# A change to a kernel

A Trainium2 kernel in raw Bass. Each change is traced through the code before it is run; then its result is given, and at the end why.

## The inputs

From the reference program:

~~~python
D_MODEL = 1024
BATCH = 1
SEQ = 256
DEPTH = 2
DEC_BATCH = 8
DEC_SEQ = 4
PAST_LEN = 256
PAGE_SIZE = 128
HEAD_DIM = 64
BLK = 128
ROPE_THETA = 10000.0
LN_EPS = 1e-5
RMS_EPS = 1e-6
TINY = 1e-30
ALPHA = (2 * DEPTH) ** 0.25
BETA = (8 * DEPTH) ** -0.25
N_EVEN = (DEPTH + 1) // 2
N_ODD = DEPTH // 2
HG_HEADS = 8
HG_DK = 64
HG_DV = 64
HG_CHUNK = 64
NSA_HEADS = 8
NSA_KV_HEADS = 2
NSA_GROUP = NSA_HEADS // NSA_KV_HEADS
CMP_BLOCK = 32
SEL_BLOCK = 64
SEL_RATIO = SEL_BLOCK // CMP_BLOCK
SEL_TOPN = 8
SEL_FORCE = 1e4
NSA_WINDOW = 512
EVEN_SPLITS = (HG_HEADS * HG_DK, HG_HEADS * HG_DK, HG_HEADS * HG_DV, HG_HEADS * HG_DV,
               NSA_HEADS * HEAD_DIM, 2 * NSA_KV_HEADS * HEAD_DIM, 2 * NSA_KV_HEADS * HEAD_DIM,
               2 * NSA_KV_HEADS * HEAD_DIM, 3 * NSA_HEADS)
EVEN_IN = sum(EVEN_SPLITS)
EVEN_MIX = HG_HEADS * HG_DV + NSA_HEADS * HEAD_DIM
DIL_HEADS = 16
DIL_CONFIGS = ((128, 1), (512, 4), (2048, 16))
DIL_MAX_WINDOW = 2048
PEER_HEADS = 8
~~~

The reference program's inputs, by name, type and shape:

~~~text
x_prompt: float32 [1, 256, 1024]
x_sample: float32 [8, 4, 1024]
state_hgrn: float32 [1, 8, 8, 64, 64]
cache_cmp_kv: float32 [1, 20, 128, 2, 2, 64]
cache_slc_kv: float32 [1, 20, 128, 2, 2, 64]
cache_win_kv: float32 [1, 8, 256, 2, 2, 64]
cache_dil_kv: float32 [1, 8, 256, 2, 16, 64]
page_table: int32 [8, 2]
hg_gamma: float32 [3, 512]
even_w_in: float32 [1, 1024, 3352]
even_w_out: float32 [1, 1024, 1024]
hg_norm_g: float32 [1, 512]
nsa_cmp_pe: float32 [1, 32, 2, 64]
odd_w_in: float32 [1, 1024, 3072]
odd_w_out: float32 [1, 1024, 1024]
ln_mix_g: float32 [2, 1024]
ln_mix_b: float32 [2, 1024]
peer_w_q: float32 [2, 1024, 2048]
peer_sub_keys: float32 [2, 8, 2, 128, 128]
peer_u: float32 [2, 16384, 1024]
peer_v: float32 [2, 16384, 1024]
ln_ffn_g: float32 [2, 1024]
ln_ffn_b: float32 [2, 1024]
~~~

## The kernel

This version passes the check below. Parts that the changes do not touch are left out, as marked.

~~~python
from contextlib import ExitStack
import numpy as np
import concourse.bass as bass
from concourse import mybir
F32 = mybir.dt.float32
U32 = mybir.dt.uint32
I32 = mybir.dt.int32
ALU = mybir.AluOpType
ACT = mybir.ActivationFunctionType
AX = mybir.AxisListType.X
D = 1024
KC = D // 128
SEQ = 256
DEC_B, DEC_T = 8, 4
NS = DEC_B * DEC_T
PAST = 256
PAGE = 128
NPG = PAST // PAGE
NTOK = SEQ + NS
ROWS = (128, 128, NS)
TILES = len(ROWS)
# ... lines 22 to 24 left out
HD = 64
SCALE = HD ** -0.5
HG = 8
KV, GR = 2, 4
NBLK = PAST // 32
# ... lines 30 to 34 left out
PH, PK, NK = 8, 16, 128
# ... lines 36 to 42 left out
TOP = 229344
W_OUT_AT = TOP - 4 * (KC // 2) * 2 * D
LEVELS = (1, 2, 4, 8, 16, 32, 64)
V0, G0, Q0, CMP0, SLC0, WIN0, GATE0, EVEN_ROWS = 0, 512, 1024, 1536, 1792, 2048, 2304, 2328
def shape_constants():
# ... lines 48 to 84 left out
    parts = dict(
        ident=np.eye(128), cos=cos, sin=sin, causal=causal, dil_mask=dil_mask, dil_count=dil_count,
# ... lines 87 to 90 left out
    at, cols = {}, []
# ... lines 92 to 94 left out
        at[name] = (n, a.shape[1:])
        cols.append(a.reshape(128, -1))
    s, t = p[:, None], p[None, :]
    levels = [s == t] + [(s // (2 * m) == t // (2 * m)) & (s // m % 2 == 0) & (t // m % 2 == 1) for m in LEVELS]
    return np.concatenate(cols, 1), at, np.stack(levels, 1).astype(np.uint32)
CONST, CONST_AT, LEVEL_MASKS = shape_constants()
class Steps:
    def __init__(self, k, eng, name):
        self.sem, self.eng, self.n = k.sem(name), eng, 0
    def __call__(self, ins):
        self.n += 1
        ins.then_inc(self.sem, 1)
        self.eng.wait_ge(self.sem, self.n)
class Core:
    def __init__(self, nc, ctx):
        self.nc, self.ctx, self.serial, self.stage_sems = nc, ctx, 0, []
        self.stored, self.n_stored = nc.alloc_semaphore("stored"), 0
        self.side, self.side_set, self.side_sems, self.side_taken, self.hold_side_set = False, 0, {}, [], False
# ... lines 113 to 115 left out
        self.const = self.sbuf("const", list(CONST.shape))
        self.ps = ctx.enter_context(nc.psum_tensor("ps", [128, 8, 512], F32))
    def sem(self, name, role=None):
        if self.side and role:
            key = (role, self.side_set)
            if key not in self.side_sems:
                self.side_sems[key] = self.nc.alloc_semaphore(f"side{self.side_set}_{role}")
                self.stage_sems.append(self.side_sems[key])
            self.side_taken.append(self.side_sems[key])
            return self.side_sems[key]
# ... lines 126 to 129 left out
    def store(self, sp, dst, src):
        self.n_stored += 1
        sp.dma_start(dst, src).then_inc(self.stored, 16)
# ... lines 133 to 144 left out
        self.dve_steps.sem = self.sem("dve_steps")
# ... lines 146 to 149 left out
    def sbuf(self, name, shape, dt=F32, ctx=None):
        self.serial += 1
        return (ctx or self.ctx).enter_context(self.nc.sbuf_tensor(f"{name}_{self.serial}", shape, dt))
    def c(self, name):
        n, shape = CONST_AT[name]
        size = int(np.prod(shape))
        flat = self.const[:, n:n + size]
        if len(shape) == 2:
            return flat.rearrange("p (a b) -> p a b", b=shape[1])
        return flat
    def bank(self, b):
        return self.ps[:, b, :]
def bc(ap, axis, n):
    ap = ap.unsqueeze(axis)
    shape = list(ap.shape)
    shape[axis] = n
    return ap.broadcast_to(shape)
COL0 = (NS, NS + 128, 0)
# ... lines 168 to 174 stand in the diff
        @block.sync
        def _(sp):
# ... lines 177 to 182 stand in the diff
        self.ticks, self.parts, self.sems, self.done = ticks, {}, k.take_side_sems(), []
        self.weights = [weight] * ticks
    def on(self, engine):
        def keep(part):
            self.parts[engine] = part
        return keep
    def run(self, name, eng):
        count = 0
        if name in self.parts:
            for _ in self.parts[name](eng):
                count += 1
                yield
            assert count == self.ticks, (count, self.ticks)
        else:
            for _ in range(self.ticks):
                yield
def wait_all(eng, done):
    for sem, n in done:
        eng.wait_ge(sem, n)
def alone(k, *stages, scalar=None, following=(), loads=None):
    with k.nc.Block() as block:
        @block.tensor
        def _(pe):
            for stage in stages:
                for _ in stage.run("tensor", pe):
                    pass
        @block.vector
        def _(dve):
            for stage in stages:
                for _ in stage.run("vector", dve):
                    pass
        @block.scalar
        def _(act):
            for stage in scalar or stages:
                for _ in stage.run("scalar", act):
                    pass
        @block.gpsimd
        def _(pool):
            for stage in stages:
                if "gpsimd" in stage.parts:
                    stage.parts["gpsimd"](pool)
        @block.sync
        def _(sp):
            for part in ("early loads", "sync"):
                for stage in loads or stages:
                    if part in stage.parts:
                        stage.parts[part](sp)
            for stage in following:
                stage.parts.pop("early loads")(sp)
ALL_BANKS = tuple(range(8))
SIDE_BANKS = tuple(range(2, 8))
def transposes(k, name, groups, banks=ALL_BANKS, loads=(), early=False, after=(), by=("vector", "scalar")):
    nc, nb = k.nc, len(banks)
    turned, v_out, s_out, loaded = [k.sem(name, n) for n in ("turned", "v_out", "s_out", "loaded")]
    ident, n_by = k.c("ident"), len(by)
    stage = Stage(k, len(groups) + 1, 0.9)
    stage.read = [(turned, len(groups))]
    sizes = [(srcs[0].shape[0], int(np.prod(srcs[0].shape[1:]))) for srcs, _ in groups]
    copies = {"vector": (v_out, nc.vector.tensor_copy), "scalar": (s_out, nc.scalar.copy)}
    outs = [copies[engine] for engine in by]
    stage.done = [(outs[side][0], len(range(side, len(groups), n_by))) for side in range(n_by)]
    def out_view(i):
        (rows, width), (srcs, dst) = sizes[i], groups[i]
# ... lines 246 to 250 left out
    def _(sp):
        for dst, src in loads:
            sp.dma_start(dst, src).then_inc(loaded, 16)
    @stage.on("tensor")
    def _(pe):
        if loads:
            pe.wait_ge(loaded, 16 * len(loads))
        wait_all(pe, after)
        for i, (srcs, dst) in enumerate(groups):
            rows, width = sizes[i]
            j = i - nb
            if j >= 0:
                pe.wait_ge(outs[j % n_by][0], j // n_by + 1)
# ... lines 264 to 268 left out
    def take_out(eng, side):
        done, copy = outs[side]
        yield
        for i in range(len(groups)):
            if i % n_by == side:
                eng.wait_ge(turned, i + 1)
                copy(groups[i][1], out_view(i)).then_inc(done, 1)
            yield
    for side, engine in enumerate(by):
        stage.on(engine)(lambda eng, side=side: take_out(eng, side))
    return stage
def transpose_x(k, name, tiles=(0, 1, 2), banks=ALL_BANKS, after=(), by=("vector", "scalar")):
    groups = []
    for t in tiles:
        for c in range(0, KC, 4):
# ... lines 284 to 296 stand in the diff
    for j in range(len(widths)):
        for half in range(2):
            for t in tiles:
                ticks += [[("multiply", j, half, t, sub)] for sub in range(2)]
        for t in tiles:
            ticks[-1].append(("leave", jobs.index((j, t))))
    stage = Stage(k, len(ticks), 1.0)
    def load(sp, i):
        j, half = loads[i]
# ... lines 306 to 308 left out
    def _(sp):
        for i in range(slots):
            load(sp, i)
    @stage.on("sync")
    def _(sp):
        for i in range(slots, len(loads)):
            sp.wait_ge(half_done, n_t * (i - slots + 1))
            load(sp, i)
    @stage.on("tensor")
    def _(pe):
        for tick in ticks:
            for what, *rest in tick:
                if what == "multiply":
                    j, half, t, sub = rest
                    i, load = jobs.index((j, t)), 2 * j + half
# ... lines 324 to 330 stand in the diff
                                                start=(half == 0 and c == 0), stop=(half == 1 and c == 3))
                    if sub == 1:
                        last.then_inc(half_done, 1)
            yield
# ... lines 335 to 348 stand in the diff
    w_v = w.rearrange("(c p) n -> p c n", p=128)
    landed = [k.sem(name, f"w_landed{i}") for i in range(slots)]
    piece_done, v_out, s_out = [k.sem(name, n) for n in ("piece_done", "v_out", "s_out")]
    pieces, ticks, jobs, ends = [], [], [], []
    for at, width in groups:
        n_j, n_c = width // 512, 2048 // width
        base = len(jobs)
        jobs += [(base + j, at // 512 + j) for j in range(n_j)]
# ... lines 357 to 363 left out
    for at, base, n_j, done in ends:
# ... lines 365 to 367 left out
    stage = Stage(k, len(ticks), 1.9)
    stage.weights[-1] = 0.8
    n_by = len(by)
    copies = {"vector": (v_out, nc.vector.tensor_copy), "scalar": (s_out, nc.scalar.copy)}
    outs = [copies[engine] for engine in by]
    stage.done = [(outs[side][0], len(range(side, len(jobs), n_by))) for side in range(n_by)]
    def load(sp, i):
        c0, n_c, at, width = pieces[i]
# ... lines 376 to 379 left out
        def _(sp):
            for i in range(slots):
                load(sp, i)
        @stage.on("sync")
        def _(sp):
            for i in range(slots, len(pieces)):
                sp.wait_ge(piece_done, i - slots + 1)
                load(sp, i)
# ... lines 388 to 406 left out
    def take_out(eng, side, done, copy):
        for tick in ticks:
            for what, *rest in tick:
                if what == "leave" and rest[0] % n_by == side:
                    job, ready = rest
                    eng.wait_ge(piece_done, ready)
                    copy(out(jobs[job][1]), k.bank(banks[job])[0:r, :]).then_inc(done, 1)
            yield
    for side, engine in enumerate(by):
        stage.on(engine)(lambda eng, side=side: take_out(eng, side, *outs[side]))
    return stage
def project_cols(k, name, w, n, outT, wbuf, toks=(slice(0, NTOK),), banks=ALL_BANKS, by=("vector", "scalar")):
    nc, nb, slots = k.nc, len(banks), wbuf.shape[1]
# ... lines 420 to 424 left out
    product = k.sem(name, "product")
    outs = [k.sem(name, {"vector": "v_out", "scalar": "s_out"}[engine]) for engine in by]
    n_cols, n_by = n // 128, len(by)
    stage = Stage(k, 2 * n_cols + 1, 0.7 + n_tok / 256)
    def load(sp, j):
        sp.dma_start(wbuf[:, j % slots, :, :], w_v[:, :, 256 * j:256 * (j + 1)]).then_inc(landed[j % slots], 16)
    @stage.on("early loads")
    def _(sp):
        for j in range(slots):
            load(sp, j)
    @stage.on("sync")
    def _(sp):
        for j in range(slots, n // 256):
            sp.wait_ge(product, 2 * (j - slots + 1))
            load(sp, j)
    @stage.on("tensor")
    def _(pe):
        for i in range(n_cols):
# ... lines 443 to 445 left out
            if i >= nb:
                pe.wait_ge(outs[(i - nb) % n_by], (i - nb) // n_by + 1)
# ... lines 448 to 455 left out
            last.then_inc(product, 1)
            yield
        yield
    def take_out(eng, side, done, copy):
        for _ in range(2):
            yield
        for i in range(n_cols):
            if i % n_by == side:
                eng.wait_ge(product, i + 1)
# ... lines 465 to 470 left out
    copies = {"vector": nc.vector.tensor_copy, "scalar": nc.scalar.copy}
    for side, engine in enumerate(by):
        stage.on(engine)(lambda eng, side=side, engine=engine: take_out(eng, side, outs[side], copies[engine]))
    return stage
def norm_first(k, z, stats, variance):
    nc, step = k.nc, k.dve_steps
# ... lines 477 to 481 left out
    nc, step = k.nc, k.dve_steps
# ... lines 483 to 485 left out
    nc, step = k.nc, k.dve_steps
    step(nc.vector.tensor_tensor(z, z, gain, ALU.mult))
    step(nc.vector.tensor_tensor(out, z, bias, ALU.add))
def project_out_and_norm(k, name, catT, w_piece, gain, bias, w, gb, z, stats, tiles=(0, 1, 2), banks=ALL_BANKS, before_loads=(),
# ... lines 490 to 493 left out
    n_t, pieces = len(tiles), KC // 2
    per = [len(w_piece(i, w[:, 0])) for i in range(pieces)]
    stage = Stage(k, pieces * n_t * 2 + 3 * n_t, 1.9)
    stage.weights[pieces * n_t * 2:] = [3.6, 1.6, 3.1] * n_t
    stage.tile_done = [[(normed, n + 1)] for n in range(n_t)]
    stage.rows_in = rows_in or (row_landed, 32)
    by_tile = slots >= pieces
    order = [(i, n) for n in range(n_t) for i in range(pieces)] if by_tile else [(i, n) for i in range(pieces) for n in range(n_t)]
    def bank(n, h):
        return k.bank(banks[2 * n + h])
    def load(sp, i):
        for dst, src in w_piece(i, w[:, i % slots]):
            sp.dma_start(dst, src).then_inc(landed[i % slots], 16)
    @stage.on("early loads")
    def _(sp):
        for sem, n in before_loads:
            sp.wait_ge(sem, n)
        for i in range(slots):
            if not in_place:
                load(sp, i)
    @stage.on("sync")
    def _(sp):
        if not rows_in:
            sp.dma_start(gb[:, 0, :], gain.partition_broadcast(128)).then_inc(row_landed, 16)
            sp.dma_start(gb[:, 1, :], bias.partition_broadcast(128)).then_inc(row_landed, 16)
        for i in range(slots, pieces):
            sp.wait_ge(used, i - slots + 1)
            load(sp, i)
# ... lines 522 to 535 left out
        for _ in range(3 * n_t):
# ... lines 537 to 539 left out
        for _ in range(pieces * n_t * 2):
# ... lines 541 to 557 left out
    def _(act):
        for _ in range(pieces * n_t * 2):
            yield
        for n, t in enumerate(tiles):
            act.wait_ge(variance, n + 1)
            nc.scalar.activation(stats[0:ROWS[t], 15:16], stats[0:ROWS[t], 14:15], ACT.Sqrt).then_inc(rooted, 1)
            for _ in range(3):
                yield
    return stage
def rotate(k, src, dst, tile_rows, heads, tmp):
    nc, step = k.nc, k.dve_steps
# ... lines 569 to 580 left out
def attention(k, name, items, bufs, pairs=(0, 2), turn_banks=(4, 5), before_scores=(), before_values=()):
    nc, step = k.nc, k.dve_steps
    n_items = len(items)
    prob, probT, small = bufs
    scored, masked, expd, ready, turned, copied, summed, left = [
        k.sem(name, s) for s in ("scored", "masked", "expd", "ready", "prob_turned", "copied", "summed", "left")]
# ... lines 587 to 632 left out
    stage = Stage(k, len(ticks), 1.0)
    stage.weights = [work(tick) for tick in ticks]
    stage.read = [(summed, len(rounds))]
# ... lines 636 to 669 left out
                last = nc.tensor.transpose(k.bank(turn_banks[r % n_tb])[0:kn, g * 128:g * 128 + it["rows"]],
                                           view(i)[:, g, k0:k0 + kn], k.c("ident")[0:it["rows"], 0:it["rows"]])
# ... lines 672 to 738 left out
    def _(act):
# ... lines 740 to 746 left out
        def copy(r):
# ... lines 748 to 753 left out
            nc.scalar.copy(probT[0:kn, r % 2, 0:w], k.bank(turn_banks[r % n_tb])[0:kn, 0:w]).then_inc(copied, 1)
# ... lines 755 to 762 left out
class Joined(Stage):
# ... lines 764 to 768 left out
        self.parts = {}
# ... lines 770 to 773 left out
    def run(self, name, eng):
        for stage in self.stages:
            yield from stage.run(name, eng)
def attention_buffers(k, name, width, turned, ctx, items=3):
    return (k.sbuf(name + "_prob", [128, items, width], ctx=ctx), k.sbuf(name + "_probT", [128, 2, turned], ctx=ctx),
            k.sbuf(name + "_small", [128, 4, 3, 4], ctx=ctx))
class StateInputs:
    def __init__(self, k, ctx):
        self.masks = k.sbuf("level_masks", [128, len(LEVELS) + 1, 128], U32, ctx)
        self.gamma = k.sbuf("hg_gamma", [12, 128], ctx=ctx)
        self.state = k.sbuf("hg_state", [128, HG // 2, DEC_B, HD], ctx=ctx)
        self.landed, self.loads = k.sem("state_inputs_landed"), 2 + HG // 2
    def load(self, k, sp, gamma, state):
        sp.dma_start(self.gamma[:, :], gamma.rearrange("r (c p) -> (r c) p", p=128)).then_inc(self.landed, 16)
# ... lines 788 to 801 stand in the diff
        key = k.sbuf("hg_key", [128, C4, NTOK], ctx=ctx)
        tot = [k.sbuf("hg_tot", [128, C4, NTOK], ctx=ctx) for _ in range(2)]
        sg = k.sbuf("hg_sigmoid", [128, 2 * C4, NTOK], ctx=ctx)
        att = k.sbuf("hg_att", [128, 2, HG, 128], ctx=ctx)
# ... lines 806 to 828 stand in the diff
                                        small[:, 0:12].rearrange("p (r c) -> p r c", c=4),
                                        bc(small[:, 12:16], 1, 3), ALU.subtract).then_inc(s["bounds_diff"], 1)
                dve.wait_ge(s["bounds_exp"], 1)
                step(nc.vector.tensor_tensor(small[:, 28:32], small[:, 16:20], small[:, 20:24], ALU.add))
                step(nc.vector.tensor_tensor(small[:, 28:32], small[:, 28:32], small[:, 24:28], ALU.add))
                step(nc.vector.reciprocal(small[:, 28:32], small[:, 28:32]))
                step(nc.vector.tensor_tensor(small[:, 32:36], small[:, 16:20], small[:, 28:32], ALU.mult))
                step(nc.vector.tensor_scalar(small[:, 36:40], small[:, 32:36], -1.0, 1.0, ALU.mult, ALU.add))
                dve.wait_ge(s["sigmoid"], 1)
                nc.vector.tensor_tensor(pT, pT, sg[:, 0:C4, :], ALU.mult)
                for c in range(C4):
                    step(nc.vector.tensor_scalar(fT[:, c, :], sg[:, C4 + c, :], small[:, 36 + c:37 + c],
                                                 small[:, 32 + c:33 + c], ALU.mult, ALU.add))
                nc.vector.tensor_scalar(key[:, :, :], fT, -1.0, 1.0, ALU.mult, ALU.add)
# ... lines 843 to 872 stand in the diff
                for n in range(len(LEVELS) + 1):
# ... lines 874 to 885 stand in the diff
                            continue
                        m = LEVELS[n - 1]
                        old, nxt = tot[(n - 1) % 2], tot[n % 2]
                        cnt = (b - a) // (2 * m)
                        o = old[:, :, a:a + 2 * cnt].rearrange("p c (n z) -> p c n z", z=2)
                        k1, _ = halves(key, a, b, m)
                        _, q2 = halves(pT, a, b, m)
                        nc.vector.tensor_tensor(q2, q2, bc(o[:, :, :, 0], 3, m), ALU.mult)
# ... lines 894 to 900 stand in the diff
                for c in range(C4):
                    last = nc.vector.tensor_tensor(q_b[:, c, :, :], bc(pT[:, c, SMP], 1, DEC_B), k.c("batch_cols"), ALU.mult)
                step(last)
        sample_totals = tot[(s_levels - 1) % 2]
        alone(k, transposes(k, "hg_keys", [
            ([key[:, c, cols(t)] for c in range(C4)], keyT[0:ROWS[t], t, :].rearrange("p (c x) -> p c x", x=128))
            for t in range(TILES)]))
        with nc.Block() as block:
            @block.vector
            def _(dve):
                for hd in range(HG):
                    if hd >= 2:
                        dve.wait_ge(s["state_product"], hd - 1)
# ... lines 914 to 918 left out
                dve.wait_ge(s["state_product"], HG)
# ... lines 920 to 922 left out
                nc.vector.memset(k.pad[:, :], 0.0).then_inc(s["state_ready"], 1)
            @block.tensor
            def _(pe):
                mm = lambda *a, **b: nc.tensor.matmul(*a, skip_group_check=True, **b)
                for hd in range(HG):
                    odd, c = hd % 2, hd // 2
# ... lines 929 to 945 left out
                for hd in range(HG):
                    pe.wait_ge(s["spread"], hd + 1)
                    p = slice(64 * (hd % 2), 64 * (hd % 2) + 64)
                    mm(k.bank(4 + hd // 2)[p, :], keyT[0:NS, 2, HD * hd:HD * (hd + 1)],
                       v_b[:, hd % 2].rearrange("p b v -> p (b v)"), start=True, stop=True).then_inc(s["state_product"], 1)
            @block.sync
            def _(sp):
                sp.wait_ge(s["state_ready"], 1)
                k.store(sp, state_prompt[0, 0].rearrange("(c e) k v -> (e k) c v", e=2), fin[:, :, :])
                for c in range(C4):
                    dst = state_sample[0, :, 2 * c:2 * c + 2].rearrange("b h k v -> (h k) b v")
                    k.store(sp, dst, new[:, c])
    with ExitStack() as ctx:
# ... lines 959 to 963 left out
        row = k.sem("hg_row")
        block = ctx.enter_context(nc.Block())
        @block.sync
        def _(sp):
            sp.dma_start(g[:, :], norm_g.partition_broadcast(128)).then_inc(row, 16)
        @block.scalar
        def _(act):
            for t, r in enumerate(ROWS):
                nc.scalar.activation(sgate[0:r, t, :], h[0:r, t, G0:G0 + 512], ACT.Sigmoid).then_inc(s["gates"], 1)
            for t, r in enumerate(ROWS):
                act.wait_ge(s["squares"], t + 1)
                nc.scalar.activation(ms[0:r, t, 8:16], ms[0:r, t, 0:8], ACT.Sqrt).then_inc(s["root"], 1)
        @block.vector
        def _(dve):
# ... lines 978 to 991 left out
            for t, r in enumerate(ROWS):
                v.tensor_scalar(ms[0:r, t, 0:8], ms[0:r, t, 0:8], 1.0 / HD, RMS_EPS, ALU.mult, ALU.add).then_inc(s["squares"], 1)
            dve.wait_ge(s["gates"], TILES)
            each(lambda t, r, o, sq, m, root: v.tensor_tensor(sq, h[0:r, t, G0:G0 + 512], sgate[0:r, t, :], ALU.mult))
            dve.wait_ge(s["root"], TILES)
# ... lines 997 to 1001 left out
class SparseCaches:
    def __init__(self, k, ctx):
        self.rows = {n: k.sbuf("cache_" + n, [128, DEC_B, NPG, 256], ctx=ctx) for n in ("cmp", "slc", "win")}
# ... lines 1005 to 1010 left out
    def stage(self, k, state_inputs, a):
        stage = Stage(k, 1)
        nc, step = k.nc, k.dve_steps
        @stage.on("early loads")
        def _(sp):
            sp.dma_start(self.pages[:, :], a["page_table"].rearrange("b n -> (b n)").partition_broadcast(128)).then_inc(self.pages_in, 16)
        @stage.on("sync")
        def _(sp):
            state_inputs.load(k, sp, a["hg_gamma"], a["state_hgrn"])
            sp.dma_start(self.pe[:, :], a["nsa_cmp_pe"][0].rearrange("r h d -> r (h d)")).then_inc(self.loaded, 16)
            for b in range(DEC_B):
                sp.dma_start(self.rows["win"][:, b], a["cache_win_kv"][0, b].rearrange("(n p) x h d -> p n (x h d)", p=128))\
                  .then_inc(self.loaded, 16)
        @stage.on("vector")
        def _(dve):
            dve.wait_ge(self.pages_in, 16)
            step(nc.vector.tensor_copy(self.pages_f[:, :], self.pages[:, :]))
            step(nc.vector.tensor_scalar(self.pages_f[:, :], self.pages_f[:, :], float(PAGE), k.c("row"), ALU.mult, ALU.add))
            nc.vector.tensor_copy(self.index[:, :], self.pages_f[:, :]).then_inc(self.index_ready, 1)
            yield
        @stage.on("gpsimd")
        def _(pool):
            pool.wait_ge(self.index_ready, 1)
            for n in ("cmp", "slc"):
                rows = a[f"cache_{n}_kv"][0].rearrange("n p x h d -> (n p) (x h d)")
                for j in range(DEC_B * NPG):
                    nc.gpsimd.indirect_dma_start(out=self.rows[n][:, j // NPG, j % NPG, :], out_offset=None, in_=rows,
                                                 in_offset=bass.IndirectOffsetOnAxis(ap=self.index[:, j:j + 1], axis=0))\
                      .then_inc(self.gathered, 16)
        return stage
    def wait(self, eng):
        eng.wait_ge(self.gathered, 16 * 2 * DEC_B * NPG)
        eng.wait_ge(self.loaded, 16 * (1 + DEC_B))
def sparse_attention(k, h, catT, caches, outs, load_w_out):
    nc, step = k.nc, k.dve_steps
    (cmp_p, cmp_s, slc_p, slc_s, win_p, win_s) = outs
    with ExitStack() as outer:
        qs = k.sbuf("q_rows", [128, 2, TILES, 512], ctx=outer)
        qn, qr = qs[:, 0], qs[:, 1]
        gates = k.sbuf("gates", [128, TILES, 24], ctx=outer)
# ... lines 1051 to 1055 left out
        q_b = {n: k.sbuf("q_b" + n, [128, DEC_B, GR, NS], ctx=outer) for n in ("nope", "rope")}
# ... lines 1057 to 1062 left out
        with nc.Block() as block:
            @block.sync
            def _(sp):
                sp.wait_ge(rotated, 1)
                for at, prompt, sample in ((CMP0, cmp_p, cmp_s), (SLC0, slc_p, slc_s), (WIN0, win_p, win_s)):
                    k.store(sp, prompt[0, 0].rearrange("(t p) x h d -> p t (x h d)", p=128), h[:, 0:2, at:at + 256])
                    k.store(sp, sample[0].rearrange("b t x h d -> (b t) (x h d)"), h[0:NS, 2, at:at + 256])
                caches.wait(sp)
            @block.scalar
            def _(act):
                for t, r in enumerate(ROWS):
                    src = h[0:r, t, Q0:Q0 + 512].rearrange("p (kv g d) -> p g kv d", kv=KV, g=GR)
                    dst = qn[0:r, t, :].rearrange("p (g kv d) -> p g kv d", kv=KV, g=GR)
                    nc.scalar.copy(dst, src).then_inc(regrouped, 1)
                for t, r in enumerate(ROWS):
                    nc.scalar.activation(gates[0:r, t, :], h[0:r, t, GATE0:GATE0 + 24], ACT.Sigmoid).then_inc(gate_done, 1)
            @block.vector
            def _(dve):
# ... lines 1081 to 1085 left out
                nc.vector.memset(k.pad[:, :], 0.0).then_inc(rotated, 1)
# ... lines 1087 to 1105 left out
            def _(sp):
                k.wait_for_stores(sp)
# ... lines 1108 to 1120 left out
            def _(dve):
                for n in ("nope", "rope"):
                    for g in range(GR):
                        last = nc.vector.tensor_tensor(q_b[n][:, :, g, :], bc(qT[n][:, g, SMP], 1, DEC_B), k.c("batch_cols"), ALU.mult)
                nc.vector.tensor_copy(q_new[:, :, :], qT["rope"][:, :, SMP])
                dve.wait_ge(pooled, 1)
                nc.vector.tensor_copy(kc[:, :, :], k.bank(0)[:, 0:NBLK * (1 + DEC_B)].rearrange("p (i c) -> p i c", c=NBLK))
                step(nc.vector.tensor_copy(vc[:, :, :].rearrange("p i d -> p (i d)"),
                                           k.ps[0:NBLK, 1:4, :].rearrange("p a b -> p (a b)")[:, 0:128 * (1 + DEC_B)]))
# ... lines 1130 to 1180 left out
    stage = Stage(k, 4 * len(tiles), 3.0)
    @stage.on("vector")
    def _(dve):
        for n, t in enumerate(tiles):
            r = ROWS[t]
            for at in (0, 512, 1024, 1536):
                rotate(k, qk[0:r, n, at:at + 512], qk[0:r, n, at:at + 512], (t, r), HEADS // 2, tmp)
                if at == 1536:
                    nc.vector.memset(k.pad[:, :], 0.0).then_inc(rotated, 1)
                yield
    @stage.on("sync")
    def _(sp):
        for n, t in enumerate(tiles):
            sp.wait_ge(rotated, n + 1)
            dst = out_s[0].rearrange("b t x h d -> (b t) x (h d)") if t == 2 else \
                out_p[0, 0, 128 * t:128 * (t + 1)].rearrange("p x h d -> p x (h d)")
            k.store(sp, dst[:, 0, :], qk[0:ROWS[t], n, D:2 * D])
            k.store(sp, dst[:, 1, :], val[0:ROWS[t], t, :])
# ... lines 1199 to 1204 left out
        parts = []
# ... lines 1206 to 1222 left out
    loads = [[(kv[:, x, b], cache[0, b, :, x, 4 * q4:4 * q4 + 4].rearrange("(n p) h d -> p n (h d)", p=128)) for b in range(DEC_B)]
             for x in range(2)]
# ... lines 1225 to 1236 left out
    def _(sp):
        for sem, n in before.stages[0].read if before else ():
            sp.wait_ge(sem, n)
        load_keys(sp)
    @spread.on("early loads")
    def _(sp):
        for sem, n in before.stages[2].read if before else ():
            sp.wait_ge(sem, n)
        for dst, src in loads[1]:
            sp.dma_start(dst, src).then_inc(values_in, 16)
    @spread.on("vector")
    def _(dve):
        if before is None:
            k.dve_steps(nc.vector.memset(q_b[:, :, :, :, :], 0.0))
        for c in range(2):
            for e, p in enumerate(each):
                last = nc.vector.tensor_tensor(q_b[p, c, :, e, :], bc(qT[p, 2 * q4 + c, SMP], 1, DEC_B), k.c("batch_cols")[p], ALU.mult)
        last.then_inc(spread_done, 1)
        yield
    scores, new, old = [], [], [[] for _ in range(NPG)]
# ... lines 1257 to 1268 left out
    parts = [(PAST, NS, new)] + [(128 * j, 128, old[j]) for j in range(NPG)]
# ... lines 1270 to 1277 left out
def route(k, name, layer, t, qT, keysT, slots, gate, xs, ctx, bank0, routed=None, own=None, after=()):
    nc, step = k.nc, k.dve_steps
# ... lines 1280 to 1282 left out
    at = k.sbuf(name + "_at", [128, HC, PK], U32, ctx)
# ... lines 1284 to 1294 left out
    same = flat.rearrange("p (h k j) -> p h k j", k=PK, j=PK)
# ... lines 1296 to 1303 left out
    stage = Stage(k, TICKS, 1.0)
    stage.weights = [2.5 * w for w in weights]
# ... lines 1306 to 1309 left out
    def _(pe):
        wait_all(pe, after)
        for i in range(HC):
            last = nc.tensor.matmul(k.bank(bank0 + i // 4)[0:r, 128 * (i % 4):128 * (i % 4 + 1)], qT[:, i, own or cols(t)],
                                    keysT[:, i, :], start=True, stop=True, skip_group_check=True)
            if i % 8 == 7:
                last.then_inc(scored, 1)
            if i % 4 == 3:
                yield
        for _ in range(TICKS - SCORE_TICKS):
            yield
    @stage.on("scalar")
    def _(act):
        for _ in range(SCORE_TICKS):
# ... lines 1324 to 1329 left out
        for _ in range(EXP_TICK - SCORE_TICKS - COPY_TICKS):
# ... lines 1331 to 1333 left out
        for _ in range(TICKS - EXP_TICK):
# ... lines 1335 to 1337 left out
        for _ in range(SCORE_TICKS):
# ... lines 1339 to 1432 left out
        self.k, self.table, self.slots, self.gate, self.xs, self.outs = k, table, slots, gate, xs, outs
# ... lines 1434 to 1583 left out
                        last = nc.tensor.matmul(k.bank(c)[0:m, :], k.c("ident" if t < 2 else "fold")[:, 0:m],
                                                self.acc[:, 512 * c:512 * (c + 1)], start=False, stop=True, skip_group_check=True)
# ... lines 1586 to 1588 left out
        before = sum(1 for done, _ in VISITS if done < layer)
# ... lines 1590 to 1602 left out
def side_ticks(k, stages, name, eng, ended, base):
    for n, stage in enumerate([Stage(k, 0)] + stages):
        yield from stage.run(name, eng)
        eng.drain().then_inc(ended, 1)
        yield
        eng.wait_ge(ended, 4 * (base + n + 1))
        eng.drain()
        yield
def experts_and_side_work(k, experts, windows):
# ... lines 1612 to 1615 left out
    def both(name, eng):
        main = {"tensor": experts.tensor, "vector": experts.vector, "scalar": experts.scalar}[name](eng)
        base = 0
        for (a, b), (_, stages) in zip(spans, windows):
            side = side_ticks(k, stages, name, eng, ended, base) if stages else iter(())
# ... lines 1621 to 1631 left out
        for _ in main:
# ... lines 1633 to 1635 left out
        def _(pool):
            experts.pool(pool)
        @block.tensor
        def _(pe):
            both("tensor", pe)
        @block.vector
        def _(dve):
            both("vector", dve)
        @block.scalar
        def _(act):
            both("scalar", act)
# ... lines 1647 to 1668 left out
def dilated_tile(k, name, t, a, o, val, kT):
    r, tiles = ROWS[t], (t,)
    stages = [transpose_x(k, name + "_x", tiles, SIDE_BANKS)]
    with ExitStack() as outer:
        catT = k.xT
        qT = k.sbuf(name + "_qT", [128, HP, COL0[t] + r], ctx=outer)
        with ExitStack() as inner:
            qk = k.sbuf(name + "_qk", [128, 1, 2 * D], ctx=inner)
            with ExitStack() as load:
                wbuf = k.sbuf(name + "_w", [128, 3, 2048], ctx=load)
# ... lines 1679 to 1697 left out
    stage = transposes(k, name + "_qk", groups, SIDE_BANKS)
    @stage.on("sync")
    def _(sp):
        k.wait_for_stores(sp)
    return stage
def mix_out(k, name, t, a, w, ctx, before_loads=()):
# ... lines 1704 to 1708 left out
def sample_groups(k, name, some, a, qT, kT, val, cached, ctx):
    q_b = k.sbuf(name + "_q_b", [128, 2, DEC_B, 2, NS], ctx=ctx)
    stages, before = [], None
# ... lines 1712 to 1736 left out
def late_routing(k, name, t, a, route_tile):
    r = ROWS[t]
    with ExitStack() as late:
        qT = k.sbuf(name + "_qT", [128, 2 * PH, r], ctx=late)
        keysT = k.sbuf(name + "_keysT", [128, 2 * PH, NK], ctx=late)
        with ExitStack() as load:
            wbuf = k.sbuf(name + "_w", [128, 3, 2048], ctx=load)
            rows = k.sbuf(name + "_rows", [128, 2 * PH * 128], ctx=load)
# ... lines 1745 to 1752 left out
def first_mixer(k, a, o, load_w_out):
    with ExitStack() as ctx:
        h = k.sbuf("h", [128, TILES, EVEN_ROWS], ctx=ctx)
        w_in = a["even_w_in"][0]
        widths = [512, 512, 512, 512, 280]
        caches = SparseCaches(k, ctx)
        fin = k.sbuf("hg_fin", [128, HG // 2, HD], ctx=ctx)
        new = k.sbuf("hg_new", [128, HG // 2, DEC_B, HD], ctx=ctx)
        with ExitStack() as hg:
# ... lines 1762 to 1777 stand in the diff
                         load_w_out)
def build(nc, a, o):
    with ExitStack() as whole:
# ... lines 1781 to 1787 stand in the diff
                return [(dst, w_out[256 * i:256 * (i + 1)].rearrange("(c p) n -> p c n", p=128))]
            return [(dst[64 * kv:64 * kv + 64], w_out[512 + 256 * kv + 128 * (i - 2):512 + 256 * kv + 128 * (i - 1)]
                     .rearrange("(g d) n -> d g n", d=HD)) for kv in range(KV)]
        w = nc.alloc_sbuf_tensor_at("even_w_out", [128, KC // 2, 2, D], F32, offset=W_OUT_AT)
        load_w_out, w_out_in = Stage(k, 0), k.sem("w_out_in")
        @load_w_out.on("sync")
        def _(sp):
            pieces = [move for i in range(KC // 2) for move in even_piece(i, w[:, i])]
            for dst, src in pieces:
                sp.dma_start(dst, src).then_inc(w_out_in, 16)
            sp.wait_ge(w_out_in, 16 * len(pieces))
        first_mixer(k, a, o, load_w_out)
        k.fresh_semaphores()
        with ExitStack() as ctx:
# ... lines 1802 to 1813 left out
            with ExitStack() as first:
                keysT = k.sbuf("peer_keysT", [128, 2 * PH, NK], ctx=first)
                qT_last = k.sbuf("peer_qT1", [128, 2 * PH, 128], ctx=first)
                with ExitStack() as load:
                    qT = (k.sbuf("peer_qT0", [128, 2 * PH, 128], ctx=load), qT_last, k.sbuf("peer_qT2", [128, 2 * PH, NS], ctx=load))
                    rows = k.sbuf("peer_q", [128, 2 * PH * 128], ctx=load)
                    keys = rows[:, :].rearrange("p (a b) -> p a b", b=128)
                    turn = turn_keys(k, "peer_keys", a["peer_sub_keys"][0], keys, keysT, (6, 7))
                    order, outs = (2, 0, 1), []
# ... lines 1823 to 1839 left out
                    alone(k, turn, *outs, *chains[0], first_route, *later,
                          scalar=(turn, outs[0], outs[1], chains[0][0], outs[2], *chains[0][1:], *later, first_route),
                          loads=(turn, chains[0][1], outs[0]))
# ... lines 1843 to 1886 left out
~~~

## The check

Each version is built for the chip and then run in the instruction-level simulator with its race detector on. The run must end, and the outputs must be finite and agree with the reference within bounds. A version can fail by a data race, a semaphore race, a deadlock, NaN or inf, wrong values, a read of memory that it has not written, or a refusal by the build. The simulator fills memory that was never written with NaN and refuses most reads of bytes that still belong to an earlier tile.

## Change 1, to the kernel above

~~~diff
--- before.py
+++ after.py
@@ -168,7 +168,7 @@
 SMP = slice(0, NS)
 def cols(t):
     return slice(COL0[t], COL0[t] + ROWS[t])
-def load_inputs(k, x_prompt, x_sample, const):
+def load_inputs(k, x_prompt, x_sample, const, following):
     nc = k.nc
     loaded = k.sem("loaded")
     with nc.Block() as block:
@@ -177,6 +177,8 @@
             sp.dma_start(k.const[:, :], const).then_inc(loaded, 16)
             sp.dma_start(k.x[:, 0:2, :], x_prompt.rearrange("o (t p) d -> p (o t) d", p=128)).then_inc(loaded, 16)
             sp.dma_start(k.x[0:NS, 2, :], x_sample.rearrange("b t d -> (b t) d")).then_inc(loaded, 16)
+            for stage in following:
+                stage.parts.pop("early loads")(sp)
             sp.wait_ge(loaded, 48)
 class Stage:
     def __init__(self, k, ticks, weight=1.0):
@@ -284,13 +286,15 @@
             groups.append(([k.x[0:ROWS[t], t, (c + j) * 128:(c + j + 1) * 128] for j in range(4)],
                            k.xT[:, c:c + 4, cols(t)]))
     return transposes(k, name, groups, banks, after=after, by=by)
-def project_rows(k, name, w, widths, out, wbuf, tiles=(0, 1, 2), banks=ALL_BANKS):
+def project_rows(k, name, w, widths, out, wbuf, tiles=(0, 1, 2), banks=ALL_BANKS, by=("vector", "scalar")):
     nc, nb, slots = k.nc, len(banks), wbuf.shape[1]
     starts = [sum(widths[:i]) for i in range(len(widths))]
     w_v = w.rearrange("(c p) n -> p c n", p=128)
     landed = [k.sem(name, f"w_landed{i}") for i in range(slots)]
-    half_done, product, v_out, s_out = [k.sem(name, n) for n in ("half_done", "product", "v_out", "s_out")]
-    n_t = len(tiles)
+    half_done, v_out, s_out = [k.sem(name, n) for n in ("half_done", "v_out", "s_out")]
+    n_t, n_by = len(tiles), len(by)
+    copies = {"vector": (v_out, nc.vector.tensor_copy), "scalar": (s_out, nc.scalar.copy)}
+    outs = [copies[engine] for engine in by]
     loads = [(j, half) for j in range(len(widths)) for half in range(2)]
     jobs = [(j, t) for j in range(len(widths)) for t in tiles]
     ticks = []
@@ -324,7 +328,7 @@
                     if sub == 0:
                         pe.wait_ge(landed[load % slots], 16 * (load // slots + 1))
                         if half == 0 and i >= nb:
-                            pe.wait_ge((v_out, s_out)[(i - nb) % 2], (i - nb) // 2 + 1)
+                            pe.wait_ge(outs[(i - nb) % n_by][0], (i - nb) // n_by + 1)
                     for c in (2 * sub, 2 * sub + 1):
                         last = nc.tensor.matmul(k.bank(banks[i % nb])[0:ROWS[t], 0:widths[j]], k.xT[:, 4 * half + c, cols(t)],
                                                 wbuf[:, load % slots, c, 0:widths[j]],
@@ -335,14 +339,14 @@
     def take_out(eng, side, done, copy):
         for tick in ticks:
             for what, *rest in tick:
-                if what == "leave" and rest[0] % 2 == side:
+                if what == "leave" and rest[0] % n_by == side:
                     i = rest[0]
                     j, t = jobs[i]
                     eng.wait_ge(half_done, 2 * n_t * j + n_t + i % n_t + 1)
                     copy(out(j, t), k.bank(banks[i % nb])[0:ROWS[t], 0:widths[j]]).then_inc(done, 1)
             yield
-    stage.on("vector")(lambda dve: take_out(dve, 0, v_out, nc.vector.tensor_copy))
-    stage.on("scalar")(lambda act: take_out(act, 1, s_out, nc.scalar.copy))
+    for side, engine in enumerate(by):
+        stage.on(engine)(lambda eng, side=side: take_out(eng, side, *outs[side]))
     return stage
 def project_wide(k, name, w, groups, out, wbuf, t, banks, after=(), by=("vector", "scalar"), resident=False):
     nc, slots, r = k.nc, wbuf.shape[1], ROWS[t]
@@ -788,14 +792,14 @@
         sp.dma_start(self.masks[:, :, :], k.level_masks).then_inc(self.landed, 16)
         for c in range(HG // 2):
             sp.dma_start(self.state[:, c, :, :], state[0, :, 2 * c:2 * c + 2].rearrange("b h k v -> (h k) b v")).then_inc(self.landed, 16)
-def recurrence(k, h, hT, cat, inputs, fin, new, norm_g, state_prompt, state_sample):
+def recurrence(k, h, hT, cat, inputs, rows, fin, new, norm_g, state_prompt, state_sample):
     nc, step = k.nc, k.dve_steps
     C4 = 4
     pT = hT[:, 0:C4, :]
     fT = hT[:, C4:2 * C4, :]
     s = {n: k.sem("hg_" + n) for n in (
         "gamma_turned", "bounds_diff", "bounds_exp", "sigmoid", "cross_product", "spread", "state_product", "out_product",
-        "state_ready", "squares", "root", "gates")}
+        "state_ready", "squares", "root", "gates", "prepared")}
     products, factors = [[k.sem(f"hg_{n}_tile{t}") for t in range(TILES)] for n in ("products", "factors")]
     with ExitStack() as ctx:
         masks, s0 = inputs.masks, inputs.state
@@ -806,23 +810,61 @@
         cross = k.sbuf("hg_cross", [128, HG, 128], ctx=ctx)
         att_s = k.sbuf("hg_att_s", [NS, HG, NS], ctx=ctx)
         small = k.sbuf("hg_small", [128, 48], ctx=ctx)
-        q_b = k.sbuf("hg_q_b", [128, C4, DEC_B, NS], ctx=ctx)
+        q_b = sg[:, :, :].rearrange("p a t -> p (a t)")[:, 0:C4 * DEC_B * NS].rearrange("p (c b t) -> p c b t", c=C4, b=DEC_B)
         keyT = k.sbuf("hg_keyT", [128, TILES, 512], ctx=ctx)
         v_b = k.sbuf("hg_v_b", [NS, 2, DEC_B, HD], ctx=ctx)
+        s_levels = 3
+        lanes = lambda n: (0, 1, 2) if n < s_levels else (0, 1)
+        def level_bank(t, odd):
+            if t == 2:
+                return k.bank(6)[0:NS, C4 * NS * odd:C4 * NS * (odd + 1)]
+            return k.bank(2 + 2 * t + odd)
+        def levels(pe):
+            for n in range(len(LEVELS) + 1):
+                for t in lanes(n):
+                    pe.wait_ge(factors[t] if n else s["prepared"], n or 1)
+                    for hd in range(HG):
+                        p = slice(64 * (hd % 2), 64 * (hd % 2) + 64)
+                        dst = level_bank(t, hd % 2)[0:ROWS[t], (hd // 2) * ROWS[t]:(hd // 2 + 1) * ROWS[t]]
+                        last = nc.tensor.matmul(dst, key[p, hd // 2, cols(t)], pT[p, hd // 2, cols(t)], start=True, stop=True,
+                                                skip_group_check=True)
+                    last.then_inc(products[t], 1)
+                    yield
+            for t in range(2):
+                pe.wait_ge(factors[t], len(LEVELS) + 1)
+            for hd in range(HG):
+                p = slice(64 * (hd % 2), 64 * (hd % 2) + 64)
+                last = nc.tensor.matmul(k.bank(2 + hd % 2)[:, (hd // 2) * 128:(hd // 2 + 1) * 128], key[p, hd // 2, cols(0)],
+                                        pT[p, hd // 2, cols(1)], start=True, stop=True, skip_group_check=True)
+            last.then_inc(s["cross_product"], 1)
+            yield
         with nc.Block() as block:
+            @block.sync
+            def _(sp):
+                rows.parts["sync"](sp)
             @block.tensor
             def _(pe):
                 pe.wait_ge(inputs.landed, 16 * inputs.loads)
-                nc.tensor.transpose(k.bank(0)[:, 0:12], inputs.gamma[:, :], k.c("ident")[0:12, 0:12]).then_inc(s["gamma_turned"], 1)
+                nc.tensor.transpose(k.bank(6)[:, 0:12], inputs.gamma[:, :], k.c("ident")[0:12, 0:12]).then_inc(s["gamma_turned"], 1)
+                dense, small_work = rows.run("tensor", pe), levels(pe)
+                for _ in range(10):
+                    next(dense)
+                for _ in small_work:
+                    for _ in range(2):
+                        next(dense)
+                for _ in dense:
+                    pass
             @block.scalar
             def _(act):
                 nc.scalar.activation(sg[:, :, :], hT[:, :, :], ACT.Sigmoid).then_inc(s["sigmoid"], 1)
                 act.wait_ge(s["bounds_diff"], 1)
                 nc.scalar.activation(small[:, 16:28], small[:, 16:28], ACT.Exp).then_inc(s["bounds_exp"], 1)
+                for _ in rows.run("scalar", act):
+                    pass
             @block.vector
             def _(dve):
                 dve.wait_ge(s["gamma_turned"], 1)
-                step(nc.vector.tensor_copy(small[:, 0:12], k.bank(0)[:, 0:12]))
+                step(nc.vector.tensor_copy(small[:, 0:12], k.bank(6)[:, 0:12]))
                 step(nc.vector.tensor_tensor(small[:, 12:16], small[:, 0:4], small[:, 4:8], ALU.max))
                 step(nc.vector.tensor_tensor(small[:, 12:16], small[:, 12:16], small[:, 8:12], ALU.max))
                 nc.vector.tensor_tensor(small[:, 16:28].rearrange("p (r c) -> p r c", c=4),
@@ -843,30 +885,7 @@
                 nc.vector.memset(att[:, :, :, :], 0.0)
                 nc.vector.memset(att_s[:, :, :], 0.0)
                 step(nc.vector.tensor_copy(tot[0][:, :, :], fT))
-        s_levels = 3
-        lanes = lambda n: (0, 1, 2) if n < s_levels else (0, 1)
-        with nc.Block() as block:
-            @block.tensor
-            def _(pe):
-                for n in range(len(LEVELS) + 1):
-                    for t in lanes(n):
-                        if n:
-                            pe.wait_ge(factors[t], n)
-                        for hd in range(HG):
-                            p = slice(64 * (hd % 2), 64 * (hd % 2) + 64)
-                            dst = k.bank(2 * t + hd % 2)[0:ROWS[t], (hd // 2) * ROWS[t]:(hd // 2 + 1) * ROWS[t]]
-                            last = nc.tensor.matmul(dst, key[p, hd // 2, cols(t)], pT[p, hd // 2, cols(t)], start=True, stop=True,
-                                                    skip_group_check=True)
-                        last.then_inc(products[t], 1)
-                for t in range(2):
-                    pe.wait_ge(factors[t], len(LEVELS) + 1)
-                for hd in range(HG):
-                    p = slice(64 * (hd % 2), 64 * (hd % 2) + 64)
-                    last = nc.tensor.matmul(k.bank(6 + hd % 2)[:, (hd // 2) * 128:(hd // 2 + 1) * 128], key[p, hd // 2, cols(0)],
-                                            pT[p, hd // 2, cols(1)], start=True, stop=True, skip_group_check=True)
-                last.then_inc(s["cross_product"], 1)
-            @block.vector
-            def _(dve):
+                nc.vector.memset(k.pad[:, :], 0.0).then_inc(s["prepared"], 1)
                 def halves(x, a, b, m):
                     v = x[:, :, a:b].rearrange("p c (n z m) -> p c n z m", z=2, m=m)
                     return v[:, :, :, 0, :], v[:, :, :, 1, :]
@@ -874,12 +893,12 @@
                     for t in lanes(n):
                         dve.wait_ge(products[t], n + 1)
                         if t < 2:
-                            src = k.ps[:, 2 * t:2 * t + 2, :].rearrange("p a (b t) -> p (a b) t", t=128)
+                            src = k.ps[:, 2 + 2 * t:4 + 2 * t, :].rearrange("p a (b t) -> p (a b) t", t=128)
                             nc.vector.copy_predicated(att[:, t, :, :], bc(masks[:, n, :], 1, HG), src)
                         else:
                             for odd in range(2):
                                 nc.vector.copy_predicated(att_s[:, C4 * odd:C4 * (odd + 1), :], bc(masks[0:NS, n, 0:NS], 1, C4),
-                                                          k.bank(4 + odd)[0:NS, 0:C4 * NS].rearrange("p (h t) -> p h t", t=NS))
+                                                          level_bank(2, odd).rearrange("p (h t) -> p h t", t=NS))
                         a, b = cols(t).start, cols(t).stop
                         if n == 0:
                             nc.vector.tensor_tensor(pT[:, :, a:b], pT[:, :, a:b], fT[:, :, a:b], ALU.mult).then_inc(factors[t], 1)
@@ -894,7 +913,7 @@
                         nc.vector.tensor_tensor(k1, k1, bc(o[:, :, :, 1], 3, m), ALU.mult)
                         nc.vector.tensor_tensor(nxt[:, :, a:a + cnt], o[:, :, :, 0], o[:, :, :, 1], ALU.mult).then_inc(factors[t], 1)
                 dve.wait_ge(s["cross_product"], 1)
-                step(nc.vector.tensor_copy(cross[:, :, :], k.ps[:, 6:8, :].rearrange("p a (b t) -> p (a b) t", t=128)))
+                step(nc.vector.tensor_copy(cross[:, :, :], k.ps[:, 2:4, :].rearrange("p a (b t) -> p (a b) t", t=128)))
                 tN = tot[len(LEVELS) % 2]
                 step(nc.vector.tensor_tensor(key[:, :, cols(0)], key[:, :, cols(0)],
                                              tN[:, :, COL0[1]:COL0[1] + 1].broadcast_to([128, C4, 128]), ALU.mult))
@@ -1762,16 +1781,17 @@
             cat = k.sbuf("cat", [128, TILES, 512], ctx=hg)
             hT = k.sbuf("hT", [128, 8, NTOK], ctx=hg)
             state_inputs = StateInputs(k, hg)
+            wbuf = k.nc.alloc_sbuf_tensor_at("even_w", [128, 3, 4, 512], F32, offset=TOP - 4 * 3 * 4 * 512)
+            out = lambda j, t: h[0:ROWS[t], t, 512 * j:512 * j + widths[j]]
+            rows = project_rows(k, "even", w_in[:, 1024:], widths, out, wbuf, (0, 1, 2), (0, 1, 7), ("scalar",))
             with ExitStack() as load:
-                wbuf = k.sbuf("even_w", [128, 4, 4, 512], ctx=load)
                 wbuf_T = k.sbuf("even_wT", [128, 3, 8, 256], ctx=load)
-                out = lambda j, t: h[0:ROWS[t], t, 512 * j:512 * j + widths[j]]
-                rows = project_rows(k, "even", w_in[:, 1024:], widths, out, wbuf)
                 columns = project_cols(k, "even_T", w_in, 1024, hT, wbuf_T)
-                alone(k, transpose_x(k, "x0"), following=(rows,))
-                alone(k, caches.stage(k, state_inputs, a), rows, following=(columns,))
-                alone(k, columns)
-            recurrence(k, h, hT, cat, state_inputs, fin, new, a["hg_norm_g"][0], o["state_prompt"], o["state_sample"])
+                prepare = caches.stage(k, state_inputs, a)
+                load_inputs(k, a["x_prompt"], a["x_sample"], a["const"], (prepare, columns, rows))
+                alone(k, transpose_x(k, "x0"))
+                alone(k, prepare, columns, loads=(columns, prepare))
+            recurrence(k, h, hT, cat, state_inputs, rows, fin, new, a["hg_norm_g"][0], o["state_prompt"], o["state_sample"])
             alone(k, transposes(k, "cat", [([cat[0:r, t, 128 * c:128 * (c + 1)] for c in range(4)], k.xT[:, 0:4, cols(t)])
                                            for t, r in enumerate(ROWS)]))
         sparse_attention(k, h, k.xT, caches, [o[n] for n in ("cmp_p", "cmp_s", "slc_p", "slc_s", "win_p", "win_s")],
@@ -1781,7 +1801,6 @@
         k = Core(nc, whole)
         k.pad = k.sbuf("progress", [128, 1])
         k.level_masks = a["level_masks"]
-        load_inputs(k, a["x_prompt"], a["x_sample"], a["const"])
         w_out = a["even_w_out"][0]
         def even_piece(i, dst):
             if i < 2:
~~~

### Trace

1. The diff, hunk by hunk.
   - `load_inputs` gains `following` and issues those stages' early loads before `sp.wait_ge(loaded, 48)`.
   - `project_rows` gains `by`, drops the `product` semaphore, and turns its parity arithmetic into `n_by` arithmetic.
   - `recurrence` takes `rows` and adds the semaphore `prepared`. `q_b` becomes a view of `sg`. Gamma moves from bank 0 to 6, the level products move to banks 2-5 and 6, and the cross product moves to 2-3.
   - Two blocks become one, in which PE interleaves `rows` with `levels`.
   - `first_mixer` places `even_w` at `TOP - 24576` with 3 slots, gives `rows` banks (0, 1, 7) and ScalarE only, and calls `load_inputs`. `build` loses its own call.

2. Does anything use the inputs before the moved load? Between the old call and `first_mixer`, the printed lines only define `w_out`, `even_piece`, `w`, `load_w_out` and `w_out_in`. `transpose_x(k, "x0")` runs in the block after `load_inputs`, whose sync stream ends on `wait_ge(loaded, 48)` over three DMAs of 16. Const, including `k.c("row")` for the page index, has landed by then.

3. Early loads. `prepare` loads `pages`, `columns` loads 3 slots of `wbuf_T`, and `rows` loads 3 slots of `even_w`. Each is popped, so `alone(..., loads=(columns, prepare))` cannot issue them twice. `columns` has 1024/256 = 4 loads. Its sync part waits `product` ≥ 2 for the fourth, then `prepare` issues the state, `pe` and window loads. VectorE runs `prepare` first on `pages_in` 16, already in flight. PE needs nothing from `prepare`, so `columns` advances. No cycle.

4. `rows` with one reader. There are 5 widths × 3 tiles = 15 jobs over 3 banks. Job 3 reuses bank 0 and waits `outs[0][0]` ≥ 1, which is ScalarE's copy of job 0, itself waiting `half_done` ≥ 4. Job 7 waits ≥ 5, the copy of job 4 in the same bank 1. Job 14 waits ≥ 12, the copy of job 11 in bank 7. Load 3 waits `half_done` ≥ 3, when load 0's three tiles are finished. Load 9 waits ≥ 21, when loads 0 to 6 are finished, and load 6 held slot 0. All counts close.

5. Generator counts. `rows` has 5 × 2 × 3 × 2 = 60 ticks. `levels` yields 3 × 3 + 5 × 2 + 1 = 20 times. PE takes 10 dense ticks, then 2 per yield: 50. `next(dense)` never runs out, and the closing loop takes the last 10 and meets `assert count == self.ticks`.

6. Can the merged block hang? PE transposes gamma first, with no dependence on `rows`. VectorE signals `bounds_diff`, ScalarE does Exp and signals `bounds_exp`, and VectorE reaches `prepared`. ScalarE enters `rows.run` only after Exp. PE's first 10 dense ticks touch jobs 0 to 2, which wait on weights only. Level 0 waits `prepared` 1, whose chain needs no dense copy. Later dense waits need ScalarE copies of halves that PE issued earlier. The order has no loop.

7. The removed block boundary. It ordered VectorE's preparation of `key`, `pT`, `att` and `tot[0]` ahead of PE. Now `step(...tot[0]...)` is followed by `memset(k.pad...).then_inc(s["prepared"], 1)`, and PE waits on it for every lane at n = 0. VectorE is a strict FIFO and the step before the memset waits for completion. VectorE's first `copy_predicated` waits `products[t]` ≥ 1, which follows from `prepared`. At n = 3, PE waits `factors[t]` ≥ 3; at n = 7 it waits ≥ 7; the cross product waits ≥ 8. VectorE increments once per n, 8 for tiles 0 and 1 and 3 for tile 2.

8. PSUM between engines. Tile 0 uses banks 2, 3, tile 1 uses 4, 5, and `src` reads `2 + 2 * t:4 + 2 * t`, which matches. The cross product overwrites 2, 3 after `factors` ≥ 8, past VectorE's last read of them. Bank 6 first holds gamma; VectorE copies it under `step` before `prepared`. Tile 2 writes columns 0-127 and 128-255 of it and VectorE reads the same view. ScalarE reads only 0, 1, 7. No two engines meet in one bank without a wait.

9. PSUM within PE. Before, tile 2's odd and even heads went to banks 5 and 4. Now both parities share bank 6 on partitions 0-31, and consecutive matmuls take `key[p, ...]` from partitions 0-63 and then 64-127, two row tiles. Is that a collision? The Trainium skill's PSUM page states that different row tiles may not access one bank at the same time and that software must separate them. Nothing printed between hd = 0 and hd = 1 waits. On hardware this is a real hazard. The check, however, is a simulator with a race detector; the TensorE page has matmuls start and complete in program order, and each destination here is a disjoint 32-column range with `start=True, stop=True`. `start` clears bits, not data, so finished products survive. Whether the detector treats two row tiles of one engine as unordered is not shown, so this remains the open risk.

10. `q_b` in `sg`. It covers 4 × 8 × 32 = 1024 of 2304 elements, inside the first four channels. VectorE's last reads of `sg` are the `pT` product and the stepped `fT` lines, all before `prepared`. `q_b` is written after `cross_product`, and ScalarE's write of `sg` was awaited by `sigmoid`. The bytes are free.

11. `even_w`. 24576 bytes sit inside the 32768 reserved at `W_OUT_AT`. `load_w_out` is handed to `sparse_attention`, which runs after `recurrence`, so the weights are spent by then. Could the stack reach it? The printed recurrence buffers come to 46784 bytes and the printed earlier ones to about 136 KB; const is left out, so the total cannot be formed. The last two allocations, `keyT` and `v_b` (10240 bytes), are first used after the merged block on the printed lines, leaving slack in time.

12. Readers of `h` and `k.xT`. The printed preparation and level lines of VectorE never read `h`; the gates and the norm follow in later blocks. The "cat" transposes overwrite `k.xT` only after the merged block. ScalarE copies from PSUM to SBUF are legal in fp32.

13. Weighing. Waits, counts and banks between engines close. The riskiest access is tile 2's pair of row tiles in bank 6; for values, `start=True` on disjoint columns with in-order matmuls closes it, and between engines `factors[2]` does. A detector that models row tiles would report it as a race first; the space near `even_w` is a lesser risk. The forecast is a pass.

Verdict before the run: it passes the check (chance of passing: 66 in 100).

### Result

The version failed with a data race.

~~~text
PsumBankConflict: PSUM bank conflict (core 0): PE WRITE(ps) and the earlier PE WRITE(ps) both use PSUM bank 6, partitions 0-31, and nothing orders them: the earlier instruction is PE instruction #134 and engine PE is only synchronized with PE instructions through #105. PSUM collision: two Tensor Engine matmuls from different row tiles (stationary operands at SBUF partitions 0 and 64, tiling mode 64x32) write the same PSUM bank quadrant (partitions 0-31 and 0-31) without ordering. The PE array runs different row tiles of one tiling mode concurrently; on trn2 this is NRT error 1004 (PSUM_COLLISION) at 4 or more fp32 columns per matmul and silently wrong sums at 1-2 columns.
Prior Instruction I-447 :  PE Matmult wait:S[hg_prepared_57]>=1 out=[dt.float32@ps_set+3072:[[4096, 32], [1, 32]]] in=[dt.float32@hT_22_set:[[2304, 64], [1, 32]], dt.float32@hg_key_64_set:[[1152, 64], [1, 32]]] start_tensor_calc=True stop_tensor_calc=True tile_size=(64, 32) tile_position=(0, 0) 
Current Instruction I-448 :  PE Matmult out=[dt.float32@ps_set+3200:[[4096, 32], [1, 32]]] in=[dt.float32@hT_22_set+147456:[[2304, 64], [1, 32]], dt.float32@hg_key_64_set+73728:[[1152, 64], [1, 32]]] start_tensor_calc=True stop_tensor_calc=True tile_size=(64, 32) tile_position=(64, 0) 
~~~

## Trying a fix

Step 9 found this fault. Instructions I-447 and I-448 are tile 2's hd = 0 and hd = 1 at n = 0: tile positions (0, 0) and (64, 0), offsets 3072 and 3200, both bank 6. A repair must make PE wait between parities; dense rows need banks 0, 1 and 7.

~~~diff
--- before.py
+++ after.py
@@ -800,5 +800,5 @@
     s = {n: k.sem("hg_" + n) for n in (
         "gamma_turned", "bounds_diff", "bounds_exp", "sigmoid", "cross_product", "spread", "state_product", "out_product",
-        "state_ready", "squares", "root", "gates", "prepared")}
+        "state_ready", "squares", "root", "gates", "prepared", "evens")}
     products, factors = [[k.sem(f"hg_{n}_tile{t}") for t in range(TILES)] for n in ("products", "factors")]
     with ExitStack() as ctx:
@@ -824,5 +824,8 @@
                 for t in lanes(n):
                     pe.wait_ge(factors[t] if n else s["prepared"], n or 1)
-                    for hd in range(HG):
+                    for hd in (0, 2, 4, 6, 1, 3, 5, 7) if t == 2 else range(HG):
+                        if t == 2 and hd == 1:
+                            last.then_inc(s["evens"], 1)
+                            pe.wait_ge(s["evens"], n + 1)
                         p = slice(64 * (hd % 2), 64 * (hd % 2) + 64)
                         dst = level_bank(t, hd % 2)[0:ROWS[t], (hd // 2) * ROWS[t]:(hd // 2 + 1) * ROWS[t]]
~~~

For tile 2, hd = 6 now raises `evens`, and hd = 1 waits for n + 1, so the two row tiles are separated at n = 0, 1 and 2. The next level's even heads already wait on `factors[2]`. The product count stays one per level and PE waits only on its own earlier work, so no cycle arises. One semaphore is added. The remaining risk is a second fault hidden behind this one, around `even_w` or `q_b`. Chance of passing: 80 in 100.

The patched version passed the check.

The pass confirms that the `evens` wait orders tile 2's row tiles in bank 6; the patched version was not run on a chip. It cures the fault and gives up the overlap of tile 2's odd heads with its even heads, keeping the rest of the change. The sentence "A repair must make PE wait between parities" is too strong: a separate bank for each parity would also keep the row tiles apart, although this layout already uses all eight banks and would have to be repacked for that.

## Why change 1 failed

The deciding rule is the one on the Trainium skill's PSUM page: different row tiles may not access one bank at the same time, and software has to order them. Disjoint columns and a single engine's queue do not do so. Before the change `k.bank(2 * t + hd % 2)` gave tile 2's parities banks 4 and 5. A chip is harmed too: the page measured error 1004 at 4 or more columns.

The trace in hindsight. Step 9 reached the exact pair, quoted the rule and called it "a real hazard", then discounted it with "matmuls start and complete in program order, and each destination here is a disjoint 32-column range". Both statements are true, but neither removes the hazard. Ordered starts and ends do not mean no overlap: the TensorE page shows row tiles starting about 4 ns apart while earlier ones still stream. The PSUM page counts the collision by bank × quadrant, not by column. The remark on `start` clearing only bits was beside the point.

The step also left open that the race detector might excuse one engine racing itself, although the check lists a data race as a failure.

Step 13 repeated the error with "for values, `start=True` on disjoint columns with in-order matmuls closes it", and forecast a pass over a pair that no wait separates on any schedule. The printed `p = slice(64 * (hd % 2), ...)` beside `level_bank` was enough to decide it. The counts in steps 4 and 5 hold on recount, and the patched version keeps them: its added wait lies inside a tick of `levels` and adds no yield.

To carry over. When PSUM banks are repacked, list for each bank × quadrant the start partitions of the stationary operands of all matmuls that no wait or explicit drain separates: two different row tiles of one tiling mode there need separate banks or quadrants, or a wait or an explicit drain between them, whatever their columns and however ordered the TensorE queue is.
